# A change to a kernel

A Trainium2 kernel in Tile. Each change is traced through the code before it is run; then its result is given, and at the end why.

## The inputs

From the reference program:

~~~python
D_MODEL = 1024
BATCH = 1
SEQ = 256
DEPTH = 2
N_MIXERS = 4
HEAD_DIM = 64
N_HEADS_GROUP = D_MODEL // (N_MIXERS * HEAD_DIM)
GROUP_WIDTH = N_HEADS_GROUP * HEAD_DIM
MIX_WIDTH = N_MIXERS * GROUP_WIDTH
Q_BLK = 128
GRID_W = 64
NA_ROWS = 8
NA_COLS = 16
DIFF_QK_DIM = HEAD_DIM // 2
DIL_PATTERNS = ((128, 1), (512, 4), (2048, 16))
MLA_Q_RANK = D_MODEL // 4
MLA_KV_RANK = D_MODEL // 8
MLA_NOPE = HEAD_DIM
MLA_ROPE = HEAD_DIM // 2
MLA_V = HEAD_DIM
ROPE_THETA = 10000.0
T5_BUCKETS = 32
T5_MAX_DIST = 1024
T5_HEADS = 2 * N_HEADS_GROUP
D_FF = ((8 * D_MODEL + 3 * 256 - 1) // (3 * 256)) * 256
IN_WIDTH = 9 * GROUP_WIDTH + MLA_Q_RANK + MLA_KV_RANK + MLA_ROPE
EPS = 1e-6
SB_HEADS = D_MODEL // HEAD_DIM
SW_Q_HEADS = D_MODEL // HEAD_DIM
SW_KV_HEADS = max(1, SW_Q_HEADS // 8)
SW_GROUP = SW_Q_HEADS // SW_KV_HEADS
SW_IN = (SW_Q_HEADS + 2 * SW_KV_HEADS) * HEAD_DIM
WINDOW = 128
BLOCK = 128
ROPE_THETA_2 = 500000.0
ROT_DIM = HEAD_DIM // 4
N_MIXERS_2 = 2
def setup_inputs(seed=0):
    out = dict(first_inputs(seed))
    for name, value in second_inputs(seed + 1).items():
        if name != "x":
            out[name + "_2"] = value
    return out
def setup_inputs(seed=0):
    import zlib
    import numpy as np
    out = dict(_drawn_inputs(seed))
    spreads = {}
    factors = {'na_rpb': 3.742,
     'mla_q_norm': 8.0,
     'mla_kv_norm': 5.839,
     'norm_gains_2': 2.668,
     'sw_q_gain_2': 8.0,
     'sw_k_gain_2': 8.0,
     'sw_sinks_2': 125.171}
    for name, (base, spread) in spreads.items():
        noise = np.random.default_rng([zlib.crc32(name.encode()), seed]).standard_normal(out[name].shape)
        drawn = base * np.exp(spread * noise) if base else spread * noise
        out[name] = __import__('jax').numpy.asarray(drawn.astype(out[name].dtype))
    for name, factor in factors.items():
        out[name] = (out[name] * factor).astype(out[name].dtype)
    return out
~~~

## The kernel

This version passes the check below. Parts that the changes do not touch are left out, as marked.

~~~python
import math
from contextlib import ExitStack
import numpy as np
import concourse.bass as bass
import concourse.tile as tile
from concourse import mybir
from concourse._compat import with_exitstack
F32 = mybir.dt.float32
F32R = mybir.dt.float32r
BF16 = mybir.dt.bfloat16
I32 = mybir.dt.int32
AF = mybir.ActivationFunctionType
ALU = mybir.AluOpType
PSUM = bass.MemoryType.PSUM
D = 1024
S = 256
DEPTH = 2
NF = 22
DFF = NF * 128
# ... lines 20 to 39 stand in the diff
                for j in range(2):
                    add((tag, "v", j), name, idx, 4 * j, 4, vc, 256)
            else:
                c = qc if part == "q" else kc
                for j in range(2):
                    add((tag, part, j), name, idx, 0, 8, c + 128 * j, 128)
    for l in range(DEPTH):
        for j in range(4):
            add((("low", l), j), "w_in", (l,), 2 * j, 2, 2304, 416)
# ... lines 49 to 72 left out
C_ID = 0
C_NA = C_ID + 128
C_SW = C_NA + 64
C_NU = C_SW + 384
C_FL = C_NU + 128
# ... lines 78 to 84 left out
R_QG = 0
# ... lines 86 to 90 left out
R_SU = R_MK + 256
# ... lines 92 to 126 left out
def two_pi_parts():
    parts, rest = [], 2 * math.pi
    for _ in range(4):
        m, e = math.frexp(rest)
        part = math.ldexp(math.floor(m * 256), e - 8)
# ... lines 132 to 136 left out
def kernel_body(ctx: ExitStack, tc: tile.TileContext, x_in, wst, gains, rows, pos, rpb, t5, cst_in, out):
    nc = tc.nc
    PE, ACT, DVE, POOL = nc.tensor, nc.scalar, nc.vector, nc.gpsimd
    pc = ctx.enter_context(tc.tile_pool(name="const", bufs=1))
    wk = ctx.enter_context(tc.tile_pool(name="work", bufs=2))
    pp = ctx.enter_context(tc.tile_pool(name="psum", bufs=4, space=PSUM))
    units = weight_units()
    chunks = []
    at = 0
    slot = []
    for c0 in range(0, len(units), UNITS_PER_CHUNK):
        group = units[c0:c0 + UNITS_PER_CHUNK]
        o = 0
        for u in group:
            slot.append((len(chunks), o, u[4] * u[6]))
            o += u[4] * u[6]
        chunks.append((at, o))
        at += 128 * o
    index = {u[0]: n for n, u in enumerate(units)}
# ... lines 156 to 162 stand in the diff
        nc.sync.dma_start(out=t, in_=wst[off:off + 128 * n].rearrange("(p n) -> p n", p=128))
        raw[c] = t
    def split_piece(n):
        ch, o, w = slot[n]
        while done["load"] <= min(ch + RAW_BUFS - 1, len(chunks) - 1):
            load_chunk(done["load"])
            done["load"] += 1
        hi = wk.tile([128, w], F32R, name="wh", tag="wh", bufs=W_BUFS)
        lo = wk.tile([128, w], F32R, name="wl", tag="wl", bufs=W_BUFS)
        src = raw[ch][:, o:o + w]
        ACT.activation(out=hi, in_=src, func=AF.Copy)
        DVE.tensor_tensor(out=lo, in0=src, in1=hi.bitcast(F32), op=ALU.subtract)
        split[n] = (hi, lo)
        if n + 1 == len(slot) or slot[n + 1][0] != ch:
            del raw[ch]
    def ahead(n):
        while done["split"] <= min(n, len(units) - 1):
            split_piece(done["split"])
            done["split"] += 1
    def unit(key):
# ... lines 183 to 193 stand in the diff
    hh = pc.tile([128, 2, 8, 128], F32R, name="hh")
    hl = pc.tile([128, 2, 8, 128], F32R, name="hl")
    mhalf = pc.tile([128, 8], F32, name="mhalf")
    ident = cst[:, C_ID:C_ID + 128]
    flip = cst[:, C_FL:C_FL + 128]
# ... lines 199 to 205 left out
        return wk.tile([128, w], F32, name=name, tag=name, bufs=4)
    def gbank(name):
        return pp.tile([128, 512], F32, name=name, tag="g", bufs=4)
    def dbank(name):
        return pp.tile([128, 512], F32, name=name, tag="d", bufs=4)
    def bc(ap, shape):
        return ap.to_broadcast(shape)
    def rstd_of(v, w):
        y = small(8, "ry")
        POOL.tensor_tensor(out=y[:, :w], in0=v, in1=mhalf[:, :w], op=ALU.pow)
        t = small(8, "rt")
        DVE.tensor_tensor(out=t[:, :w], in0=y[:, :w], in1=y[:, :w], op=ALU.mult)
        DVE.tensor_tensor(out=t[:, :w], in0=t[:, :w], in1=v, op=ALU.mult)
        DVE.tensor_scalar(out=t[:, :w], in0=t[:, :w], scalar1=-0.5, scalar2=1.5, op0=ALU.mult, op1=ALU.add)
        z = small(8, "rz")
# ... lines 221 to 230 stand in the diff
            jk = wk.tile([128, 512], F32, name="junk", tag="t", bufs=3)
            ACT.activation(out=jk, in_=x[:, i, j * 512:(j + 1) * 512], func=AF.Square, accum_out=ss[:, j:j + 1])
        v = small(1, "sv")
# ... lines 234 to 253 stand in the diff
            DVE.tensor_tensor(out=x[:, i, sl], in0=ps, in1=x[:, i, sl], op=ALU.add)
        else:
            DVE.scalar_tensor_tensor(out=x[:, i, sl], in0=ps, scalar=scale, in1=x[:, i, sl], op0=ALU.mult, op1=ALU.add)
    def mm3(ps, lh, ll, rh, rl, first, last):
        PE.matmul(ps, lhsT=lh, rhs=rh, start=first, stop=False)
        PE.matmul(ps, lhsT=ll, rhs=rh, start=False, stop=False)
        PE.matmul(ps, lhsT=lh, rhs=rl, start=False, stop=last)
    def gemm_a(key, ps):
        wh, wl = unit(key)
        for k in range(8):
            sl = slice(k * 128, (k + 1) * 128)
            mm3(ps, wh[:, sl], wl[:, sl], hh[:, :, k, :], hl[:, :, k, :], k == 0, k == 7)
# ... lines 266 to 275 stand in the diff
                    k = u * nk + kk
                    sl = slice(kk * n, (kk + 1) * n)
# ... lines 278 to 295 stand in the diff
    def act_tiles():
        return (wk.tile([128, 256], F32R, name="ah", tag="ah", bufs=8),
                wk.tile([128, 256], F32R, name="al", tag="al", bufs=8))
# ... lines 299 to 331 stand in the diff
            if t < n:
                tasks[t][0]()
            fill()
            if 0 <= t - 1 < n:
                tasks[t - 1][1]()
            fill()
# ... lines 338 to 340 left out
    class Filler:
# ... lines 342 to 355 left out
        def until(self, mark):
            while mark not in self.seen:
                assert self.step(), mark
    def softmax_rows(ps, widths, t, mn, p, sm, bias, start=None):
        for b, (sl, bb) in enumerate(zip(widths, bias)):
            DVE.tensor_tensor_reduce(out=t[:, sl], in0=ps[:, sl], in1=bb, scale=-1.0,
                                     scalar=1e30 if start is None else start,
                                     op0=ALU.add, op1=ALU.min, accum_out=mn[:, b:b + 1])
            ACT.activation(out=p[:, sl], in_=t[:, sl], func=AF.Exp, scale=-1.0, bias=mn[:, b:b + 1],
                           accum_out=sm[:, b:b + 1])
    HALVES = (slice(0, 256), slice(256, 512))
# ... lines 367 to 389 stand in the diff
                for j in range(2):
                    yield from gemm_a((("mix", l, m), part, j), ps[:, j * 256:(j + 1) * 256])
                t = wk.tile([128, 2, 256], F32, name="qk", tag="qk", bufs=6)
                ACT.activation(out=t.rearrange("p a b -> p (a b)"), in_=ps, func=AF.Copy,
                               scale=scale if part == "q" else 1.0)
                store[m] = t
            ps = dbank("v")
            yield from gemm_b([(("mix", l, m), "v", j) for j in range(2)], [ps[:, 0:256], ps[:, 256:512]], 256, 4)
            t = wk.tile([128, 2, 256], F32, name="v", tag="v", bufs=3)
            ACT.activation(out=t.rearrange("p a b -> p (a b)"), in_=ps, func=AF.Copy)
            vt[m] = t
            yield ("qkv", m)
# ... lines 402 to 421 stand in the diff
            yield from qkv_fill(0, 0.125)
            yield from qkv_fill(2, 0.125)
            yield from out_fill()
        fill = Filler(all_fill())
        lows = [(("low", l), j) for j in range(4)]
# ... lines 427 to 429 left out
        def low(i):
            ps = dbank("low")
            for u, key in enumerate(lows):
                wh, wl = unit(key)
                for kk in range(2):
                    k = 2 * u + kk
                    sl = slice(kk * 416, (kk + 1) * 416)
# ... lines 437 to 443 stand in the diff
            ACT.activation(out=jk[:, 256:384], in_=ps[:, 256:384], func=AF.Square, accum_out=ss[:, 1:2])
            v = small(2, "sw")
            DVE.tensor_scalar(out=v[:, 0:1], in0=ss[:, 0:1], scalar1=1.0 / 256, scalar2=EPS, op0=ALU.mult, op1=ALU.add)
            DVE.tensor_scalar(out=v[:, 1:2], in0=ss[:, 1:2], scalar1=1.0 / 128, scalar2=EPS, op0=ALU.mult, op1=ALU.add)
            r = rstd_of(v, 2)
            c = wk.tile([128, 384], F32, name="cqn", tag="p", bufs=3)
            DVE.scalar_tensor_tensor(out=c[:, 0:256], in0=ps[:, 0:256], scalar=r[:, 0:1],
                                     in1=row[:, R_MQ + 256 * l:R_MQ + 256 * (l + 1)], op0=ALU.mult, op1=ALU.mult)
# ... lines 452 to 458 stand in the diff
                DVE.tensor_tensor(out=t[:, j], in0=src, in1=cs, op=ALU.mult)
            def four(ap):
                return ap.unsqueeze(1).to_broadcast([128, 4, 16])
            POOL.tensor_tensor(out=kc[:, :, 64:80], in0=four(t[:, 0, 0, :]), in1=four(t[:, 1, 1, :]), op=ALU.subtract)
            POOL.tensor_tensor(out=kc[:, :, 80:96], in0=four(t[:, 0, 1, :]), in1=four(t[:, 1, 0, :]), op=ALU.add)
            kcat.append(kc)
            return c
# ... lines 466 to 470 left out
        def up(i):
            ps = dbank("uq")
            wh, wl = unit((("uq", l), 0))
            for k in range(2):
                sl = slice(k * 384, (k + 1) * 384)
                mm3(ps[:, 0:384], cqh[:, i, k, :], cql[:, i, k, :], wh[:, sl], wl[:, sl], k == 0, k == 1)
            p2 = dbank("ukv")
            vh, vl = unit((("ukv", l), 0))
            mm3(p2, cqh[:, i, 2, :], cql[:, i, 2, :], vh, vl, True, True)
# ... lines 480 to 486 stand in the diff
            t = wk.tile([128, 2, 4, 2, 16], F32, name="rtq", tag="rtq", bufs=1)
            for j in range(2):
                cs = cst[:, C_RQ + 32 * i + 16 * j:C_RQ + 32 * i + 16 * j + 16]
                cs = cs.unsqueeze(1).unsqueeze(1).to_broadcast([128, 4, 2, 16])
                DVE.tensor_tensor(out=t[:, j], in0=q3[:, :, 64:96].rearrange("p h (a b) -> p h a b", a=2), in1=cs, op=ALU.mult)
            POOL.tensor_tensor(out=qc[:, :, 64:80], in0=t[:, 0, :, 0, :], in1=t[:, 1, :, 1, :], op=ALU.subtract)
            POOL.tensor_tensor(out=qc[:, :, 80:96], in0=t[:, 0, :, 1, :], in1=t[:, 1, :, 0, :], op=ALU.add)
# ... lines 494 to 496 left out
            qcat.append(qc)
        def cat_t(cat, store, hp):
            ps = gbank("tp")
            for h in range(2):
                for i in range(2):
                    o = (2 * h + i) * 128
                    PE.transpose(ps[0:96, o:o + 128], cat[i][:, 2 * hp + h, :], ident)
            t = wk.tile([128, 2, 256], F32, name="qk", tag="qk", bufs=6)
# ... lines 505 to 519 stand in the diff
            cat_t(kcat, kt, hp)
            fill(1)
        vt[3] = v3
        state = {}
        def scores(m, h, c=None):
            ps = gbank("s")
            for i in range(2):
                if m == 3:
                    q, k, pr = qt[3, h // 2][:, h % 2], kt[3, h // 2][:, h % 2], slice(0, 96)
# ... lines 529 to 536 left out
            if m == 3:
                DVE.tensor_reduce(out=mn, in_=ps.rearrange("p (a b) -> p a b", a=2), axis=mybir.AxisListType.X, op=ALU.max)
                DVE.tensor_scalar(out=mn, in0=mn, scalar1=-1.0, scalar2=None, op0=ALU.mult)
                for i in range(2):
                    ACT.activation(out=p[:, HALVES[i]], in_=ps[:, HALVES[i]], func=AF.Exp, bias=mn[:, i:i + 1],
                                   accum_out=sm[:, i:i + 1])
            else:
# ... lines 544 to 550 stand in the diff
                softmax_rows(ps, HALVES, t, mn, p, sm, bias)
            DVE.reciprocal(out=rc, in_=sm)
            return p, rc
        def transposes(p, name):
            ps = gbank(name)
# ... lines 556 to 559 left out
            pt = wk.tile([128, 512], F32, name="pt", tag="pt", bufs=2)
            ACT.activation(out=pt, in_=ps, func=AF.Copy)
            return pt
        def plain_head(m, h):
# ... lines 564 to 573 left out
            def s3():
                pt = state.pop((m, h))
# ... lines 576 to 587 left out
        def diff_head(h):
# ... lines 589 to 602 left out
            def s3():
                pt = state.pop((1, h))
# ... lines 605 to 619 left out
                    on = wk.tile([128, 512], F32, name="on", tag="p", bufs=3)
# ... lines 621 to 641 left out
        last = plain_head(0, 1)
# ... lines 643 to 645 left out
            diff_out()
        tasks[-1] = (s1, s2, s3b)
# ... lines 648 to 658 stand in the diff
            gen = gemm_b(keys, [ps[:, 0:256], ps[:, 256:512]], 256, 4)
            yield next(gen)
            yield next(gen)
            if g == 0:
                yield "tile0"
            yield from gen
            t = wk.tile([128, 2, 256], F32, name="v", tag="v", bufs=3)
            ACT.activation(out=t.rearrange("p a b -> p (a b)"), in_=ps, func=AF.Copy)
            vt[g] = t
            for part, store in (("q", qt), ("k", kt)):
                ps = dbank(part)
                for j in range(2):
                    yield from gemm_a((("sb", g), part, j), ps[:, j * 256:(j + 1) * 256])
                t = wk.tile([128, 2, 256], F32, name="qk", tag="qk", bufs=6)
                ACT.activation(out=t.rearrange("p a b -> p (a b)"), in_=ps, func=AF.Copy,
                               scale=0.125 if part == "q" else 1.0)
# ... lines 675 to 690 stand in the diff
                yield from group(g)
# ... lines 692 to 699 stand in the diff
            o = (h % 2) * 64
            pr = slice(o, o + 64)
            def s1():
                fill.until(("qkv", g))
                q, k = qt[g][:, h // 2], kt[g][:, h // 2]
                ps = gbank("z")
                PE.matmul(ps[:, 0:384], lhsT=identb, rhs=maskb, start=True, stop=False)
                PE.matmul(ps[:, 0:256], lhsT=k[pr, 0:128], rhs=q[pr, :], start=False, stop=False)
# ... lines 708 to 724 left out
            def s3():
                w = state.pop(n)
                if h % 2 == 0:
                    state["o"] = gbank("o")
                ps = state["o"]
                PE.matmul(ps[pr, 0:256], lhsT=vt[g][:, 0, h * 64:(h + 1) * 64], rhs=w[:, 0:256], start=True, stop=False)
                PE.matmul(ps[pr, 128:256], lhsT=vt[g][:, 1, h * 64:(h + 1) * 64], rhs=w[:, 256:384], start=False, stop=True)
                if h % 2 == 1:
                    a = act_tiles()
                    hilo(ps[:, 0:256], *a)
                    mix[n // 2] = a
# ... lines 736 to 748 stand in the diff
            ACT.activation(out=sq, in_=ps, func=AF.Square)
            ss = small(8, "ss8")
            DVE.tensor_reduce(out=ss[:, 0:n], in_=sq.rearrange("p i h d -> p (i h) d"), axis=mybir.AxisListType.X, op=ALU.add)
            DVE.tensor_scalar(out=ss[:, 0:n], in0=ss[:, 0:n], scalar1=1.0 / 64, scalar2=EPS, op0=ALU.mult, op1=ALU.add)
            r = rstd_of(ss[:, 0:n], n)
            y = wk.tile([128, 2, heads, 64], F32, name="qn", tag="p", bufs=3)
            for i in range(2):
                DVE.tensor_tensor(out=y[:, i], in0=ps[:, i], in1=r[:, i * heads:(i + 1) * heads].unsqueeze(2).to_broadcast([128, heads, 64]), op=ALU.mult)
            y3 = y.rearrange("p i h d -> p (i h) d")
            POOL.tensor_tensor(out=y3, in0=y3, in1=row[:, gcol:gcol + 64].unsqueeze(1).to_broadcast([128, n, 64]), op=ALU.mult)
            for i in range(2):
                y16 = y[:, i, :, 0:16].rearrange("p h (a b) -> p h a b", a=2)
                t = wk.tile([128, 2, heads, 2, 8], F32, name="rts", tag="rtq", bufs=1)
                for j in range(2):
                    POOL.tensor_tensor(out=t[:, j], in0=y16, in1=rope[:, i, j].unsqueeze(1).unsqueeze(1).to_broadcast([128, heads, 2, 8]), op=ALU.mult)
                POOL.tensor_tensor(out=y[:, i, :, 0:8], in0=t[:, 0, :, 0, :], in1=t[:, 1, :, 1, :], op=ALU.subtract)
                POOL.tensor_tensor(out=y[:, i, :, 8:16], in0=t[:, 0, :, 1, :], in1=t[:, 1, :, 0, :], op=ALU.add)
            return y
        def transposed(y):
            ps = gbank("tp")
            for j in range(2):
                for i in range(2):
                    PE.transpose(ps[:, (j * 2 + i) * 128:(j * 2 + i + 1) * 128],
                                 y[:, i, 2 * j:2 * j + 2, :].rearrange("p h d -> p (h d)"), ident)
            t = wk.tile([128, 2, 256], F32, name="qk", tag="qk", bufs=6)
            ACT.activation(out=t.rearrange("p a b -> p (a b)"), in_=ps, func=AF.Copy)
            return t
        def kv_fill():
# ... lines 777 to 779 left out
            yield next(gen)
            yield "tile0"
            yield from gen
            ps3 = ps.rearrange("p (i c) -> p i c", i=2)
            v = wk.tile([128, 2, 128], F32, name="v", tag="v", bufs=3)
            ACT.activation(out=v, in_=ps3[:, :, 128:256], func=AF.Copy)
            vv.append(v)
            y = normed(ps3[:, :, 0:128].rearrange("p i (h d) -> p i h d", h=2), 2, R_KG, "k")
# ... lines 788 to 827 stand in the diff
            g, h = divmod(n, 4)
            o = (h % 2) * 64
# ... lines 830 to 836 stand in the diff
                PE.matmul(ps[:, 256:384], lhsT=q[pr, 0:128], rhs=k[pr, 0:128], start=True, stop=True)
                t = wk.tile([128, 384], F32, name="t", tag="t", bufs=3)
                p = wk.tile([128, 384], F32, name="p", tag="p", bufs=3)
                mn, sm, rc, es = small(2, "mn"), small(2, "sm"), small(2, "rc"), small(2, "es")
                softmax_rows(ps, WID, t, mn, p, sm, [cst[:, C_SW:C_SW + 256], cst[:, C_SW + 256:C_SW + 384]],
                             start=nsink[:, n:n + 1])
                ACT.activation(out=es, in_=mn, func=AF.Exp, bias=row[:, R_SI + n:R_SI + n + 1])
                DVE.tensor_tensor(out=sm, in0=sm, in1=es, op=ALU.add)
                DVE.reciprocal(out=rc, in_=sm)
# ... lines 846 to 851 stand in the diff
                for c, src in enumerate((256, 0, 128)):
                    PE.transpose(ps[:, c * 128:(c + 1) * 128], p[:, src:src + 128], ident)
                pt = wk.tile([128, 384], F32, name="pt", tag="pt", bufs=2)
                ACT.activation(out=pt, in_=ps[:, 0:384], func=AF.Copy)
                state[n] = pt
            def s3():
                pt = state.pop(n)
# ... lines 859 to 872 left out
    def toeplitz(dst, h0, add):
        for h in range(4):
            t = wk.tile([128, 384], F32, name="hank", tag="t", bufs=3)
            POOL.dma_start(out=t, in_=bass.AP(t5.tensor, t5.offset + (h0 + h) * 511, [[1, 128], [1, 384]]))
            ps = gbank("flip")
            PE.matmul(ps[:, 0:384], lhsT=flip, rhs=t, start=True, stop=True)
            if add is None:
                ACT.activation(out=dst[:, h], in_=ps[:, 0:384], func=AF.Copy)
            else:
# ... lines 882 to 892 stand in the diff
        extra = []
        for c in (C_LC, C_SB):
            t = wk.tile([128, 384], F32, name="extra", tag="p", bufs=3)
            POOL.dma_start(out=t, in_=cst_in[:, c:c + 384])
            extra.append(t)
        toeplitz(bias_d, 0, None)
        toeplitz(bias_c, 4, extra[0])
        DVE.tensor_copy(out=maskb, in_=extra[1])
        DVE.tensor_copy(out=identb, in_=ident)
        DVE.tensor_scalar(out=nsink, in0=row[:, R_SI:R_SI + 16], scalar1=-1.0, scalar2=None, op0=ALU.mult)
        DVE.tensor_scalar(out=row[:, R_QG:R_QG + 64], in0=row[:, R_QG:R_QG + 64], scalar1=0.125, scalar2=None, op0=ALU.mult)
        for l in range(DEPTH):
            li = 0.8 - 0.6 * math.exp(-0.3 * l)
            v = row[:, R_LA + 128 * l:R_LA + 128 * (l + 1)].rearrange("p (a b d) -> p a b d", a=2, b=2)
            pr = pc.tile([128, 2, 32], F32, name=f"lp{l}")
            DVE.tensor_tensor(out=pr, in0=v[:, :, 0, :], in1=v[:, :, 1, :], op=ALU.mult)
            s2 = pc.tile([128, 2], F32, name=f"ls{l}")
            DVE.tensor_reduce(out=s2, in_=pr, axis=mybir.AxisListType.X, op=ALU.add)
            ACT.activation(out=s2, in_=s2, func=AF.Exp)
            DVE.tensor_tensor(out=lam[:, l:l + 1], in0=s2[:, 0:1], in1=s2[:, 1:2], op=ALU.subtract)
            DVE.tensor_scalar(out=lam[:, l:l + 1], in0=lam[:, l:l + 1], scalar1=li, scalar2=None, op0=ALU.add)
            sl = slice(R_SU + 64 * l, R_SU + 64 * (l + 1))
            DVE.tensor_scalar(out=row[:, sl], in0=row[:, sl], scalar1=1.0 - li, scalar2=None, op0=ALU.mult)
        pf = pc.tile([128, 2], F32, name="pf")
        DVE.tensor_copy(out=pf, in_=pi)
        ang = pc.tile([128, 2, 8], F32, name="ang")
        m = pc.tile([128, 2, 8], F32, name="angm")
        for i in range(2):
            DVE.tensor_scalar(out=ang[:, i], in0=cst[:, C_IF:C_IF + 8], scalar1=pf[:, i:i + 1], scalar2=None, op0=ALU.mult)
        magic = 1.5 * 2.0 ** 23
        for j, shift in ((0, 0.25), (1, 0.0)):
            DVE.tensor_scalar(out=m, in0=ang, scalar1=1.0 / (2 * math.pi), scalar2=shift, op0=ALU.mult, op1=ALU.add)
            DVE.tensor_scalar(out=m, in0=m, scalar1=magic, scalar2=None, op0=ALU.add)
            DVE.tensor_scalar(out=m, in0=m, scalar1=-magic, scalar2=-shift, op0=ALU.add, op1=ALU.add)
            a = pc.tile([128, 2, 8], F32, name=f"red{j}")
            for n, part in enumerate(two_pi_parts()):
                DVE.scalar_tensor_tensor(out=a, in0=m, scalar=-part, in1=ang if n == 0 else a, op0=ALU.mult, op1=ALU.add)
# ... lines 930 to 962 stand in the diff
    us = weight_units()
    for c0 in range(0, len(us), UNITS_PER_CHUNK):
        cols = []
        for _, name, idx, k0, nk, c, n in us[c0:c0 + UNITS_PER_CHUNK]:
            w = a[name][idx][k0 * 128:(k0 + nk) * 128, c:c + n]
            cols.append(w.reshape(nk, 128, n).transpose(1, 0, 2).reshape(128, nk * n))
        parts.append(np.concatenate(cols, axis=1).reshape(-1))
    gains = np.concatenate([
# ... lines 971 to 985 left out
def kernel(**inputs):
# ... lines 987 to 991 left out
    arrays, args = {}, []
    for name, v in layout(inputs).items():
        arrays[f"in_{name}_dram"] = v
        args.append(nc.dram_tensor(f"in_{name}_dram", v.shape, _mybir.dt.from_np(v.dtype), kind="ExternalInput").ap())
    for i, (shape, dtype) in enumerate(_OUTS):
        dt = _mybir.dt.from_np(np.dtype(dtype))
        args.append(nc.dram_tensor(f"out_{i}_dram", shape, dt, kind="ExternalOutput").ap())
# ... lines 999 to 1002 left out
~~~

## The check

Each version is built for the chip and then run in the instruction-level simulator with its race detector on. The run must end, and the outputs must be finite and agree with the reference within bounds. A version can fail by a data race, a semaphore race, a deadlock, NaN or inf, wrong values, a read of memory that it has not written, or a refusal by the build. The simulator fills memory that was never written with NaN and refuses most reads of bytes that still belong to an earlier tile. Tile gives a tile its slot at its first write; tiles of one tag take their slots in the order in which the code first writes them, while other ready work may be reordered; a deadlock over slots is found when the kernel is built. The race detector takes semaphore waits and drains, with what follows from them, as order. Queue order serves between TensorE's matmuls and transposes, except in the row-tile case below; on another engine it does not order a compute instruction's write after an earlier compute instruction's read, whatever the distance. It also counts as data races, when nothing orders them, two engines on one PSUM bank and 32-partition quadrant, reads included; two matmuls from different row tiles of one tiling mode into one bank and quadrant; and two Pool instructions in which different Q7 cores both read or both write the same 16 partitions, the cores being counted from each operand's start partition. A wait on an engine's compute instruction covers its earlier compute instructions. Most reads of SBUF or PSUM bytes last written under another tensor's name are refused, padding included.

## Change 1, to the kernel above

~~~diff
--- before.py
+++ after.py
@@ -20,20 +20,26 @@
 EPS = 1e-6
 NEG = -1e30
 STAGES = 99
-UNITS_PER_CHUNK = 3
+UNITS_PER_CHUNK = 2
 def weight_units():
     units = []
     def add(key, name, idx, k0, nk, c0, nc):
         units.append((key, name, idx, k0, nk, c0, nc))
     def ffn(tag, gate, up, down):
-        def gu(f):
+        def dn(f):
+            add((tag, "d", f), down[0], down[1], f, 1, 0, D)
+        for part, (name, idx, c) in (("g", gate), ("u", up)):
+            for j in range(2):
+                add((tag, part, "head", j), name, idx, 4 * j, 4, c, 256)
+        for f in range(2, NF):
             add((tag, "g", f), gate[0], gate[1], 0, 8, gate[2] + f * 128, 128)
+            if f == 3:
+                dn(0)
             add((tag, "u", f), up[0], up[1], 0, 8, up[2] + f * 128, 128)
-        gu(0)
-        for f in range(NF):
-            if f + 1 < NF:
-                gu(f + 1)
-            add((tag, "d", f), down[0], down[1], f, 1, 0, D)
+            if f >= 3:
+                dn(f - 2)
+        dn(NF - 2)
+        dn(NF - 1)
     def qkv(tag, name, idx, qc, kc, vc, first):
         for part in first:
             if part == "v":
@@ -156,7 +162,7 @@
     raw = {}
     split = {}
     done = {"load": 0, "split": 0}
-    RAW_BUFS, W_BUFS, AHEAD = 3, 6, 3
+    RAW_BUFS, W_BUFS, LIVE = 3, 7, 6
     def load_chunk(c):
         off, n = chunks[c]
         t = wk.tile([128, n], F32, name="raw", tag="raw", bufs=RAW_BUFS)
@@ -183,11 +189,10 @@
         n = index[key]
         ahead(n)
         return split[n]
-    def used(key):
-        n = index[key]
-        ahead(n + AHEAD)
     def free(key):
         del split[index[key]]
+        while len(split) < LIVE and done["split"] < len(units):
+            ahead(done["split"])
     cst = pc.tile([128, C_END], F32, name="cst")
     row = pc.tile([128, R_END], F32, name="row")
     x = pc.tile([128, 2, D], F32, name="x")
@@ -221,10 +226,13 @@
         DVE.tensor_tensor(out=z[:, :w], in0=y[:, :w], in1=t[:, :w], op=ALU.mult)
         return z[:, :w]
     gain_t = {}
-    def load_gain(n):
-        t = wk.tile([128, D], F32, name="gb", tag="gb", bufs=1)
-        POOL.dma_start(out=t, in_=gains[n:n + 1, :].broadcast_to([128, D]))
-        gain_t[n] = t
+    gain_n = [0]
+    def gains_to(n):
+        while gain_n[0] <= min(n, 10):
+            t = wk.tile([128, D], F32, name="gb", tag="gb", bufs=2)
+            POOL.dma_start(out=t, in_=gains[gain_n[0]:gain_n[0] + 1, :].broadcast_to([128, D]))
+            gain_t[gain_n[0]] = t
+            gain_n[0] += 1
     def x_rstd(i):
         ss = small(2, "ss")
         for j in range(2):
@@ -234,20 +242,40 @@
         DVE.tensor_tensor(out=v, in0=ss[:, 0:1], in1=ss[:, 1:2], op=ALU.add)
         DVE.tensor_scalar(out=v, in0=v, scalar1=1.0 / D, scalar2=EPS, op0=ALU.mult, op1=ALU.add)
         return rstd_of(v, 1)
-    def norm_tile(n, i):
+    xns = {}
+    def norm_pre(n, i):
         r = x_rstd(i)
-        g = gain_t[n]
         for j in range(2):
             xn = wk.tile([128, 512], F32, name="xn", tag="p", bufs=3)
             sl = slice(j * 512, (j + 1) * 512)
-            DVE.scalar_tensor_tensor(out=xn, in0=x[:, i, sl], scalar=r, in1=g[:, sl], op0=ALU.mult, op1=ALU.mult)
+            DVE.scalar_tensor_tensor(out=xn, in0=x[:, i, sl], scalar=r, in1=gain_t[n][:, sl], op0=ALU.mult, op1=ALU.mult)
+            xns[i, j] = xn
+        if i == 1:
+            del gain_t[n]
+            gains_to(n + 2)
+    def norm_post(i):
+        for j in range(2):
+            xn = xns.pop((i, j))
             ps = gbank("tp")
             for k in range(4):
                 PE.transpose(ps[:, k * 128:(k + 1) * 128], xn[:, k * 128:(k + 1) * 128], ident)
-            hv = hh[:, i, 4 * j:4 * j + 4, :].rearrange("p k t -> p (k t)")
-            lv = hl[:, i, 4 * j:4 * j + 4, :].rearrange("p k t -> p (k t)")
-            ACT.activation(out=hv, in_=ps, func=AF.Copy)
-            DVE.tensor_tensor(out=lv, in0=ps, in1=hv.bitcast(F32), op=ALU.subtract)
+            hilo(ps, hh[:, i, 4 * j:4 * j + 4, :].rearrange("p k t -> p (k t)"),
+                 hl[:, i, 4 * j:4 * j + 4, :].rearrange("p k t -> p (k t)"))
+    def finish(i, banks, scale, nxt):
+        for j in range(2):
+            residual(i, j, banks[i][j], scale)
+        if nxt == 4:
+            r = x_rstd(i)
+            for j in range(2):
+                sl = slice(j * 512, (j + 1) * 512)
+                DVE.scalar_tensor_tensor(out=x[:, i, sl], in0=x[:, i, sl], scalar=r, in1=gain_t[4][:, sl], op0=ALU.mult, op1=ALU.mult)
+            nxt = 5
+        if nxt is not None:
+            norm_pre(nxt, i)
+        else:
+            for j in range(2):
+                sl = slice(j * 512, (j + 1) * 512)
+                nc.sync.dma_start(out=out[0, i * 128:(i + 1) * 128, sl], in_=x[:, i, sl])
     def residual(i, j, ps, scale=None):
         sl = slice(j * 512, (j + 1) * 512)
         if scale is None:
@@ -266,10 +294,9 @@
             if k == 3:
                 yield
         free(key)
-        used(key)
         yield
-    def gemm_b(keys, outs, n, nk):
-        for i in range(2):
+    def gemm_b(keys, outs, n, nk, tiles=(0, 1)):
+        for i in tiles:
             for u, key in enumerate(keys):
                 wh, wl = unit(key)
                 for kk in range(nk):
@@ -278,18 +305,36 @@
                     mm3(outs[i], hh[:, i, k, :], hl[:, i, k, :], wh[:, sl], wl[:, sl], k == 0, k == 7)
                 if i == 1:
                     free(key)
-                    used(key)
                 yield
-    def rows_product(key, ah, al, banks, tiles=(0, 1), last_use=True, first=False, last=False):
+    def rows_product(key, ah, al, banks, tiles=(0, 1), first=False, last=False):
         wh, wl = unit(key)
         for i in tiles:
             tk = slice(i * 128, (i + 1) * 128)
             for j in range(2):
                 sl = slice(j * 512, (j + 1) * 512)
                 mm3(banks[i][j], ah[:, tk], al[:, tk], wh[:, sl], wl[:, sl], first, last)
-        if last_use:
+        if 1 in tiles:
             free(key)
-            used(key)
+    def rows_steps(keys, acts, scale, nxt):
+        banks = [[dbank("o") for _ in range(2)] for _ in range(2)]
+        n = len(keys)
+        for c in range(n - 3):
+            while acts(c) is None:
+                yield
+            for i in range(2):
+                rows_product(keys[c], *acts(c), banks, (i,), first=c == 0)
+                yield
+        for i in range(2):
+            for c in range(n - 3, n):
+                while acts(c) is None:
+                    yield
+                rows_product(keys[c], *acts(c), banks, (i,), last=c == n - 1)
+                yield
+            if i == 0:
+                finish(0, banks, scale, nxt)
+        if nxt is not None:
+            norm_post(0)
+        finish(1, banks, scale, nxt)
     def hilo(src, hi, lo):
         ACT.activation(out=hi, in_=src, func=AF.Copy)
         DVE.tensor_tensor(out=lo, in0=src, in1=hi.bitcast(F32), op=ALU.subtract)
@@ -299,33 +344,52 @@
     def drain(gen):
         for _ in gen:
             pass
-    def ffn(tag, gain, scale):
+    def ffn(tag, scale, nxt):
+        if tag == ("ffn", 0):
+            load_hank(1)
+        acts = {}
+        heads = [gbank("gu") for _ in range(2)]
         for i in range(2):
-            norm_tile(gain, i)
-        if gain + 1 < 11:
-            load_gain(gain + 1)
-        banks = [[dbank("d") for _ in range(2)] for _ in range(2)]
-        acts = {}
-        def down(f, tiles, last_use):
-            rows_product((tag, "d", f), *acts[f], banks, tiles, last_use, first=f == 0, last=f == NF - 1)
-            if last_use:
-                del acts[f]
-        for f in range(NF):
+            for part, c in (("g", 0), ("u", 256)):
+                drain(gemm_b([(tag, part, "head", j) for j in range(2)], {i: heads[i][:, c:c + 256]}, 256, 4, (i,)))
+            if i == 0:
+                norm_post(1)
+        sgs = []
+        for i in range(2):
+            sg = wk.tile([128, 256], F32, name="sg", tag="sg", bufs=2)
+            ACT.activation(out=sg, in_=heads[i][:, 0:256], func=AF.Silu)
+            DVE.tensor_tensor(out=sg, in0=heads[i][:, 256:512], in1=sg, op=ALU.mult)
+            sgs.append(sg)
+        order = [(tag, "d", f) for f in range(NF)]
+        down = rows_steps(order, lambda c: acts.get(c), scale, nxt)
+        def steps(n):
+            for _ in range(n):
+                next(down, None)
+        for f in range(2, NF):
             ps = gbank("gu")
             drain(gemm_a((tag, "g", f), ps[:, 0:256]))
+            if f == 2:
+                pt = gbank("aT")
+                for i in range(2):
+                    for g in range(2):
+                        PE.transpose(pt[:, g * 256 + i * 128:g * 256 + (i + 1) * 128], sgs[i][:, g * 128:(g + 1) * 128], ident)
+                for g in range(2):
+                    acts[g] = act_tiles()
+                    hilo(pt[:, g * 256:(g + 1) * 256], *acts[g])
+            if f == 3:
+                steps(2)
+            if f == 12 and tag == ("ffn", 0):
+                na_bias(1)
             drain(gemm_a((tag, "u", f), ps[:, 256:512]))
             sg = wk.tile([128, 256], F32, name="sg", tag="sg", bufs=2)
             ACT.activation(out=sg, in_=ps[:, 0:256], func=AF.Silu)
             DVE.tensor_tensor(out=sg, in0=ps[:, 256:512], in1=sg, op=ALU.mult)
             acts[f] = act_tiles()
             hilo(sg, *acts[f])
-            if 1 <= f < NF - 1:
-                down(f - 1, (0, 1), True)
-        down(NF - 2, (0, 1), True)
-        for i in range(2):
-            down(NF - 1, (i,), i == 1)
-            for j in range(2):
-                residual(i, j, banks[i][j], scale)
+            if 3 <= f < NF - 1:
+                steps(2)
+                acts.pop(f - 4, None)
+        drain(down)
     def pipeline(tasks, fill, after=None):
         n = len(tasks)
         for t in range(n + 2):
@@ -367,23 +431,30 @@
     def transposed_p(p, n):
         ps = gbank("pT")
         return ps
-    def first_attention(l, gain):
-        marks = {}
-        vt, qt, kt = {}, {}, {}
-        mix = {k: None for k in range(8)}
-        banks = []
-        na = wk.tile([128, 4, 6, 64], F32, name="na", tag="na", bufs=1)
+    na_t, hanks = {}, {}
+    def load_hank(l):
+        hanks[l] = []
         for h in range(4):
-            t = wk.tile([128, 6, 64], F32, name="hank", tag="t", bufs=3)
+            t = wk.tile([128, 6, 64], F32, name="hank", tag="cat", bufs=4)
             for rl in range(2):
                 POOL.dma_start(out=t[(1 - rl) * 64:(2 - rl) * 64],
                                in_=bass.AP(rpb.tensor, rpb.offset + ((l * 4 + h) * 15 + 5 - rl) * 127,
                                            [[1, 64], [127, 6], [1, 64]]))
+            hanks[l].append(t)
+    def na_bias(l):
+        na_t[l] = []
+        for h in range(4):
+            t = wk.tile([128, 6, 64], F32, name="na", tag="na", bufs=4)
             ps = gbank("flip")
-            PE.matmul(ps[:, 0:384], lhsT=flip, rhs=t.rearrange("p a b -> p (a b)"), start=True, stop=True)
-            DVE.tensor_tensor(out=na[:, h], in0=ps[:, 0:384].rearrange("p (a b) -> p a b", a=6),
+            PE.matmul(ps[:, 0:384], lhsT=flip, rhs=hanks[l][h].rearrange("p a b -> p (a b)"), start=True, stop=True)
+            DVE.tensor_tensor(out=t, in0=ps[:, 0:384].rearrange("p (a b) -> p a b", a=6),
                               in1=cst[:, C_NA:C_NA + 64].unsqueeze(1).to_broadcast([128, 6, 64]), op=ALU.add)
-        norm_tile(gain, 0)
+            na_t[l].append(t)
+    def first_attention(l, nxt):
+        marks = {}
+        vt, qt, kt = {}, {}, {}
+        mix = {k: None for k in range(8)}
+        na = na_t[l]
         def qkv_fill(m, scale):
             for part, store in (("q", qt), ("k", kt)):
                 ps = dbank(part)
@@ -402,20 +473,8 @@
         def out_fill():
             while mix[2] is None:
                 yield
-            banks.extend([[dbank("o") for _ in range(2)] for _ in range(2)])
-            for n, k in enumerate((6, 7, 2, 3, 0, 1, 4, 5)):
-                while mix[k] is None:
-                    yield
-                if n < 7:
-                    for i in range(2):
-                        rows_product((("wo", l), k), *mix[k], banks, (i,), i == 1, first=n == 0)
-                        yield
-                else:
-                    for i in range(2):
-                        rows_product((("wo", l), k), *mix[k], banks, (i,), i == 1, first=False, last=True)
-                        for j in range(2):
-                            residual(i, j, banks[i][j])
-                        yield
+            order = (6, 7, 2, 3, 0, 1, 4, 5)
+            yield from rows_steps([(("wo", l), k) for k in order], lambda c: mix[order[c]], None, nxt)
             yield "out"
         def all_fill():
             yield from qkv_fill(1, 32.0 ** -0.5)
@@ -437,7 +496,6 @@
                     mm3(ps[:, 0:416], hh[:, i, k, :], hl[:, i, k, :], wh[:, sl], wl[:, sl], k == 0, k == 7)
                 if i == 1:
                     free(key)
-                    used(key)
             ss = small(2, "ss")
             jk = wk.tile([128, 512], F32, name="junk", tag="t", bufs=3)
             ACT.activation(out=jk[:, 0:256], in_=ps[:, 0:256], func=AF.Square, accum_out=ss[:, 0:1])
@@ -452,7 +510,7 @@
             DVE.scalar_tensor_tensor(out=c[:, 256:384], in0=ps[:, 256:384], scalar=r[:, 1:2],
                                      in1=row[:, R_MK + 128 * l:R_MK + 128 * (l + 1)], op0=ALU.mult, op1=ALU.mult)
             kc = wk.tile([128, 4, 96], F32, name="kcat", tag="cat", bufs=4)
-            t = wk.tile([128, 2, 2, 16], F32, name="rt", tag="rt2", bufs=2)
+            t = wk.tile([128, 2, 2, 16], F32, name="rt", tag="rt2", bufs=1)
             src = ps[:, 384:416].rearrange("p (a b) -> p a b", a=2)
             for j in range(2):
                 cs = cst[:, C_RK + 32 * i + 16 * j:C_RK + 32 * i + 16 * j + 16].unsqueeze(1).to_broadcast([128, 2, 16])
@@ -480,7 +538,6 @@
             if i == 1:
                 free((("uq", l), 0))
                 free((("ukv", l), 0))
-                used((("ukv", l), 0))
             q3 = ps[:, 0:384].rearrange("p (h d) -> p h d", h=4)
             qc = wk.tile([128, 4, 96], F32, name="qcat", tag="cat", bufs=4)
             ACT.activation(out=qc[:, :, 0:64], in_=q3[:, :, 0:64], func=AF.Copy, scale=96.0 ** -0.5)
@@ -505,15 +562,16 @@
             ACT.activation(out=t[0:96].rearrange("p a b -> p (a b)"), in_=ps[0:96, :], func=AF.Copy)
             store[3, hp] = t
         c0 = low(0)
-        norm_tile(gain, 1)
-        load_gain(gain + 1)
+        norm_post(1)
+        c1 = low(1)
         low_t(0, c0)
-        c1 = low(1)
         fill(2)
         up(0)
         low_t(1, c1)
         fill(2)
         up(1)
+        if l == 0:
+            prepare_more()
         fill(3)
         for hp in range(2):
             cat_t(qcat, qt, hp)
@@ -544,7 +602,7 @@
                 t = wk.tile([128, 512], F32, name="t", tag="t", bufs=3)
                 if m == 0:
                     ps4 = ps.rearrange("p (i a b) -> p i a b", i=2, a=4)
-                    bias = [na[:, h, 2 - 2 * i:6 - 2 * i].rearrange("p a b -> p (a b)") for i in range(2)]
+                    bias = [na[h][:, 2 - 2 * i:6 - 2 * i].rearrange("p a b -> p (a b)") for i in range(2)]
                 else:
                     bt = bias_d if m == 1 else bias_c
                     bias = [bt[:, h, 128 - 128 * i:384 - 128 * i] for i in range(2)]
@@ -648,11 +706,10 @@
         tasks += [plain_head(0, h) for h in range(2, 4)] + [plain_head(2, h) for h in range(4)]
         pipeline(tasks, fill)
         fill.until("out")
-    def stick(gain):
+    def stick(nxt):
         vt, qt, kt = {}, {}, {}
         mix = [None] * 8
-        banks = []
-        norm_tile(gain, 0)
+        ACT.preload_act_table_set("natural_log_exp_and_others")
         def group(g):
             ps = dbank("v")
             keys = [(("sb", g), "v", j) for j in range(2)]
@@ -675,16 +732,7 @@
                 store[g] = t
             yield ("qkv", g)
         def out_fill():
-            banks.extend([[dbank("o") for _ in range(2)] for _ in range(2)])
-            for k in range(8):
-                while mix[k] is None:
-                    yield
-                for i in range(2):
-                    rows_product((("sbo",), k), *mix[k], banks, (i,), i == 1, first=k == 0, last=k == 7)
-                    if k == 7:
-                        for j in range(2):
-                            residual(i, j, banks[i][j])
-                    yield
+            yield from rows_steps([(("sbo",), k) for k in range(8)], lambda c: mix[c], None, nxt)
             yield "out"
         def all_fill():
             for g in range(4):
@@ -692,8 +740,7 @@
             yield from out_fill()
         fill = Filler(all_fill())
         fill.until("tile0")
-        norm_tile(gain, 1)
-        load_gain(gain + 1)
+        norm_post(1)
         state = {}
         def head(n):
             g, h = divmod(n, 4)
@@ -736,13 +783,11 @@
             return s1, s2, s3
         pipeline([head(n) for n in range(16)], fill)
         fill.until("out")
-    def window(gain):
-        qT = {}
+    def window(nxt):
+        qT, qn = {}, {}
         mix = [None] * 8
-        banks = []
         kT = []
         vv = []
-        norm_tile(gain, 0)
         def normed(ps, heads, gcol, name):
             n = 2 * heads
             sq = wk.tile([128, 2, heads, 64], F32, name="sq", tag="t", bufs=3)
@@ -788,40 +833,32 @@
             k4 = wk.tile([128, 2, 4, 64], F32, name="k4", tag="p", bufs=3)
             POOL.tensor_copy(out=k4.rearrange("p i (h c) d -> p (i h) c d", c=2),
                              in_=y.rearrange("p i h d -> p (i h) d").unsqueeze(2).to_broadcast([128, 4, 2, 64]))
-            yield
-            yield
-            kT.append(transposed(k4))
-            yield
+            kT.append(k4)
         def q_fill(g):
             ps = dbank("q")
             yield from gemm_b([(("sw", g), j) for j in range(2)], [ps[:, 0:256], ps[:, 256:512]], 256, 4)
-            y = normed(ps.rearrange("p (i h d) -> p i h d", i=2, h=4), 4, R_QG, "q")
-            return y
+            qn[g] = normed(ps.rearrange("p (i h d) -> p i h d", i=2, h=4), 4, R_QG, "q")
+            yield ("q", g)
         def out_fill():
-            banks.extend([[dbank("o") for _ in range(2)] for _ in range(2)])
-            for k in range(8):
-                while mix[k] is None:
-                    yield
-                for i in range(2):
-                    rows_product((("swo",), k), *mix[k], banks, (i,), i == 1, first=k == 0, last=k == 7)
-                    if k == 7:
-                        for j in range(2):
-                            residual(i, j, banks[i][j])
-                    yield
+            yield
+            yield
+            yield from rows_steps([(("swo",), k) for k in range(8)], lambda c: mix[c], None, nxt)
             yield "out"
         def all_fill():
             yield from kv_fill()
             for g in range(4):
-                y = yield from q_fill(g)
-                yield
-                yield
-                qT[g] = transposed(y)
-                yield ("q", g)
+                yield from q_fill(g)
             yield from out_fill()
+        def q_ready(g):
+            if g < 4 and g not in qT:
+                fill.until(("q", g))
+                qT[g] = transposed(qn.pop(g))
         fill = Filler(all_fill())
         fill.until("tile0")
-        norm_tile(gain, 1)
-        load_gain(gain + 1)
+        norm_post(1)
+        fill.until(("q", 1))
+        kT[0] = transposed(kT[0])
+        q_ready(0)
         state = {}
         WID = (slice(0, 256), slice(256, 384))
         def head(n):
@@ -830,7 +867,7 @@
             pr = slice(o, o + 64)
             kv = n // 8
             def s1():
-                fill.until(("q", g))
+                q_ready(g)
                 q, k = qT[g][:, h // 2], kT[0][:, kv]
                 ps = gbank("s")
                 PE.matmul(ps[:, 0:256], lhsT=q[pr, 128:256], rhs=k[pr, :], start=True, stop=True)
@@ -846,6 +883,8 @@
                 for b in range(2):
                     DVE.tensor_scalar(out=p[:, WID[b]], in0=p[:, WID[b]], scalar1=rc[:, b:b + 1], scalar2=None, op0=ALU.mult)
                 state[n] = p
+                if h == 3:
+                    q_ready(g + 1)
             def s2():
                 p = state[n]
                 ps = gbank("pT")
@@ -882,11 +921,17 @@
                 DVE.tensor_tensor(out=dst[:, h], in0=ps[:, 0:384], in1=add, op=ALU.add)
     def prepare():
         DVE.memset(mhalf, -0.5)
-        for i in range(2):
-            ACT.dma_start(out=x[:, i], in_=x_in[0, i * 128:(i + 1) * 128, :])
+        nc.sync.dma_start(out=x[:, 0], in_=x_in[0, 0:128, :])
+        ACT.dma_start(out=x[:, 1], in_=x_in[0, 128:256, :])
+        gains_to(1)
         ACT.dma_start(out=cst, in_=cst_in[:, 0:C_END])
-        load_gain(0)
         POOL.dma_start(out=row, in_=rows.broadcast_to([128, R_END]))
+        load_hank(0)
+        ahead(3)
+        norm_pre(0, 0)
+        norm_post(0)
+        norm_pre(0, 1)
+        na_bias(0)
     def prepare_more():
         pi = pc.tile([128, 2], I32, name="pi")
         POOL.dma_start(out=pi, in_=pos)
@@ -930,33 +975,20 @@
             pi32 = float(np.nextafter(np.float32(math.pi), np.float32(0)))
             DVE.tensor_scalar(out=a, in0=a, scalar1=pi32, scalar2=-pi32, op0=ALU.min, op1=ALU.max)
             ACT.activation(out=rope[:, :, j], in_=a, func=AF.Sin)
-    def final_norm(n):
-        for i in range(2):
-            r = x_rstd(i)
-            for j in range(2):
-                sl = slice(j * 512, (j + 1) * 512)
-                DVE.scalar_tensor_tensor(out=x[:, i, sl], in0=x[:, i, sl], scalar=r, in1=gain_t[n][:, sl], op0=ALU.mult, op1=ALU.mult)
-        load_gain(n + 1)
     with tc.manual_schedule():
         prepare()
-        ahead(2)
-        prepare_more()
         stages = []
         for l in range(DEPTH):
-            stages.append(lambda l=l: first_attention(l, 2 * l))
-            stages.append(lambda l=l: ffn(("ffn", l), 2 * l + 1, None))
-        stages.append(lambda: final_norm(4))
-        stages.append(lambda: ffn(("ffn2", 0, 0), 5, 0.5))
-        stages.append(lambda: stick(6))
-        stages.append(lambda: ffn(("ffn2", 0, 1), 7, 0.5))
-        stages.append(lambda: ffn(("ffn2", 1, 0), 8, 0.5))
-        stages.append(lambda: window(9))
-        stages.append(lambda: ffn(("ffn2", 1, 1), 10, 0.5))
-        for s in stages[:STAGES]:
-            s()
-        for i in range(2):
-            for j in range(2):
-                nc.sync.dma_start(out=out[0, i * 128:(i + 1) * 128, j * 512:(j + 1) * 512], in_=x[:, i, j * 512:(j + 1) * 512])
+            stages.append((first_attention, (l,), 2 * l + 1))
+            stages.append((ffn, (("ffn", l), None), 2 * l + 2))
+        stages.append((ffn, (("ffn2", 0, 0), 0.5), 6))
+        stages.append((stick, (), 7))
+        stages.append((ffn, (("ffn2", 0, 1), 0.5), 8))
+        stages.append((ffn, (("ffn2", 1, 0), 0.5), 9))
+        stages.append((window, (), 10))
+        stages.append((ffn, (("ffn2", 1, 1), 0.5), None))
+        for n, (f, args, nxt) in enumerate(stages[:STAGES]):
+            f(*args, nxt if n + 1 < STAGES else None)
 def layout(inputs):
     a = {k: np.asarray(v) for k, v in inputs.items()}
     parts = []
~~~

### Trace

1. The hunks in order.
 - Chunks shrink from 3 weight units to 2. The ffn units become four "head" units, then g/u from f=2 with d units between them.
 - `W_BUFS` 7, `LIVE` 6; `used` goes and `free` now refills.
 - Gains: tag "gb" has 2 slots and `gains_to`.
 - `norm_tile` splits into `norm_pre` (tag "p") and `norm_post` (g banks, `hh`, `hl`); `finish` is new.
 - `gemm_b` takes `tiles`; `rows_steps` is new, on four d banks.
 - `ffn` is rewritten: token-major heads, bank `pt`, `steps`.
 - `load_hank` uses tag "cat"; `na_bias` uses four "na" tiles.
 - `first_attention`: `low(1)` comes earlier, `prepare_more` moves inside, rt2 has one slot.
 - `stick` preloads an activation table.
 - `window`: `qn`, `q_ready`, later transposes.
 - `prepare` and the stage list are rebuilt.

2. SBUF space. Raw was 3 x 3072 x 4 = 36864 bytes and is 3 x 2048 x 4 = 24576, so -12288. wh and wl gain one 4096-byte slot each, +8192. "gb" gains +4096. The sum is 0. na stays at 6144 as four tiles of 1536; hank in "cat" is 1536, as kcat is; rt2 drops 256. The total falls by 256 bytes.

3. Does unit order match use order in ffn? Units: head g0, g1, u0, u1, g2, u2, g3, d0, u3, d1, g4, u4, d2, ..., g21, u21, d19, d20, d21. Use: heads; f=2 runs g2, u2; f=3 runs g3, `steps(2)`, u3, `steps(2)`. Each `steps(2)` is one c, since `rows_steps` yields once per tile. f=4 takes d2, f=20 takes d18, and `drain(down)` takes 19, 20, 21. They agree. The heads hold four units across both tiles and the final trio three; `free` tops up to six, with seven slots. The wo keys keep the previous order.

4. Raw: splitting chunk ch loads up to ch+2, which needs the slot of ch-1. All units of ch-1 were split earlier in unit order, so the slot returns. The host packing calls the same `weight_units()` and constant.

5. Head arithmetic. `gemm_b(..., {i: heads[i][:, c:c + 256]}, 256, 4, (i,))` gives k = 4u + kk from 0 to 7, starting at 0 and stopping at 7. The u group starts after g has ended in that bank; its start clears bits, not data, as the Trainium skill's PSUM page states, so g stays readable. `sgs[i]` is token-major; `pt[:, g * 256 + i * 128 ...]` receives its transposes, so `acts[g]` is feature by 256 tokens, the form `rows_product` slices with `ah[:, tk]`. The sg tag's two slots are held until f=2's transposes, which precede f=2's own sg.

6. In `hilo` for g=1, ACT reads `pt` while DVE may still read g=0 in the same bank. Tile serializes two engines on one bank of one tensor, so no collision is left.

7. g banks. heads[0], tp, tp, heads[1] make four, and slots are given at first write. At f=12 `ps` is half filled while `na_bias(1)` takes four flip banks. The fourth needs the first flip's slot, which DVE has read; slots come from a free pool, so `ps` need not give way. The hanks were loaded at ffn 0's start, after kcat and qcat were last read. Both partition halves are written before flip reads them.

8. `rows_steps`: c=0 has first; the last key has last, once per tile. `finish(0)` reads banks[0][*] while PE writes banks[1][*], which are other banks. All acts exist by then, so the attention tasks hold no "p" tile against the two xn. Then `norm_post(0)` consumes them before `finish(1)` writes two more. Those pass into the next stage: in attention c0 takes the third slot, then `norm_post(1)` frees two before c1. In ffn it comes between heads[0] and heads[1]; in stick and window after "tile0", which precedes any i=1 read of `hh`.

9. Gains. `gains_to(1)` loads 0 and 1. `norm_pre(0,1)` loads 2, and at n=3 gain 5 joins gain 4. ffn 1 has nxt=4: x is scaled by gain 4, then nxt=5 runs `norm_pre(5, i)`. After i=1, `gains_to(7)` loads 6 and 7 into slots whose readers have all been issued. n=10 is the last gain. The numbers match the old sequence, the old `final_norm` included. Stage argument counts fit each function.

10. Is a product of the moved `prepare_more` read too early? bias_d, bias_c, lam, nsink, scaled R_SU and R_QG, rope, maskb and identb serve scores, the diff heads, stick or window, all later. Fills before it are projections into d banks. `low` reads R_MQ and R_MK, which it does not alter. extra holds two "p" slots after c0 and c1 are transposed.

11. Window and "p" with three slots. `fill.until(("q", 1))` leaves k4, qn[0], qn[1]: exactly three, because the k row's y is released by the copy. Then k4 and qn[0] are transposed. In the pipeline, p(n), p(n-1) and qn[1] are live. Can qn[2] jam? q_fill(2) needs five steps; with three fills per trip it lands at t=1 after s2(0). Its DVE write waits for p(0), released by PE transposes in s2(0), whose operand was scaled earlier. PE does not wait on that DVE write, so it moves.

12. At t=3 Exp(3) waits for p(2) or qn[1]. PE transposes qn[1] after scores(3) without needing ACT, so a slot returns. The g banks then hold s(3), tp, perhaps an output bank, and pT(2): at most four. At t=3 q_fill(3) ends; qn[2], qn[3] and p(3) are live once s2(2) has freed p(2), and p(4) waits for s2(3), which sits later on PE but depends on nothing blocked. qn[2] goes at s1(7). Only if ten fill steps ran before s1(3) would three qn tiles starve p; the `Filler` call body is left out, and one step per call stays clear with three fills per trip.

13. qk needs kT plus four qT, five of six slots. The final output DMAs follow `residual` on x. `ACT.preload_act_table_set("natural_log_exp_and_others")` names a set that holds exp and ln, per the Trainium skill's ScalarE page; whether the builder offers the call is not shown.

14. Weighing: no certain fault was found. The riskiest new access is the first write of qn[2] and qn[3] in tag "p", closed by `qT[g] = transposed(qn.pop(g))` at h == 3 together with s2's transposes. Next are the flip banks at f=12. A pass is forecast, with a slot deadlock as the main remaining doubt.

Verdict before the run: it passes the check (chance of passing: 80 in 100).

### Result

The version passed the check.

## Why change 1 passed

A near version deadlocked:

~~~text
DeadlockException: Deadlock detected!
Tile wh_431 (needed by I-433, InstActivation from kernel.py::179) is waiting for a slot of tag 'wh' (without tag= or offset=, a tile's tag is its name) of pool 'work' (bufs=7); all of that tag's slots are held by hank_168, hank_173, wh_285, wh_295, wh_356, wh_410, wh_427.
Tile raw_565 (needed by I-566, InstDMACopy from kernel.py::169) is waiting for a slot of tag 'raw' (without tag= or offset=, a tile's tag is its name) of pool 'work' (bufs=3); all of that tag's slots are held by raw_283, raw_354, raw_425.
If the tiles on a line above must be live at the same time, raise bufs= for their tag or give some of them another tag.
[cut]
~~~

From that version to this one (the hunks that bear on the fault; one other is left out):

~~~diff
--- before.py
+++ after.py
@@ -346,4 +346,6 @@
             pass
     def ffn(tag, scale, nxt):
+        if tag == ("ffn", 0):
+            load_hank(1)
         acts = {}
         heads = [gbank("gu") for _ in range(2)]
@@ -377,4 +379,6 @@
             if f == 3:
                 steps(2)
+            if f == 12 and tag == ("ffn", 0):
+                na_bias(1)
             drain(gemm_a((tag, "u", f), ps[:, 256:512]))
             sg = wk.tile([128, 256], F32, name="sg", tag="sg", bufs=2)
@@ -428,27 +432,28 @@
         ps = gbank("pT")
         return ps
+    na_t, hanks = {}, {}
+    def load_hank(l):
+        hanks[l] = []
+        for h in range(4):
+            t = wk.tile([128, 6, 64], F32, name="hank", tag="cat", bufs=4)
+            for rl in range(2):
+                POOL.dma_start(out=t[(1 - rl) * 64:(2 - rl) * 64],
+                               in_=bass.AP(rpb.tensor, rpb.offset + ((l * 4 + h) * 15 + 5 - rl) * 127,
+                                           [[1, 64], [127, 6], [1, 64]]))
+            hanks[l].append(t)
+    def na_bias(l):
+        na_t[l] = []
+        for h in range(4):
+            t = wk.tile([128, 6, 64], F32, name="na", tag="na", bufs=4)
+            ps = gbank("flip")
+            PE.matmul(ps[:, 0:384], lhsT=flip, rhs=hanks[l][h].rearrange("p a b -> p (a b)"), start=True, stop=True)
+            DVE.tensor_tensor(out=t, in0=ps[:, 0:384].rearrange("p (a b) -> p a b", a=6),
+                              in1=cst[:, C_NA:C_NA + 64].unsqueeze(1).to_broadcast([128, 6, 64]), op=ALU.add)
+            na_t[l].append(t)
     def first_attention(l, nxt):
         marks = {}
         vt, qt, kt = {}, {}, {}
         mix = {k: None for k in range(8)}
-        na = []
-        hank = []
-        for hp in range(2):
-            t = wk.tile([128, 2, 6, 64], F32, name="hank", tag="wh", bufs=W_BUFS)
-            for rl in range(2):
-                for h in range(2):
-                    POOL.dma_start(out=t[(1 - rl) * 64:(2 - rl) * 64, h],
-                                   in_=bass.AP(rpb.tensor, rpb.offset + ((l * 4 + 2 * hp + h) * 15 + 5 - rl) * 127,
-                                               [[1, 64], [127, 6], [1, 64]]))
-            hank.append(t)
-        def na_bias():
-            for hp in range(2):
-                t = wk.tile([128, 2, 6, 64], F32, name="na", tag="na", bufs=2)
-                for h in range(2):
-                    ps = gbank("flip")
-                    PE.matmul(ps[:, 0:384], lhsT=flip, rhs=hank[hp][:, h].rearrange("p a b -> p (a b)"), start=True, stop=True)
-                    DVE.tensor_tensor(out=t[:, h], in0=ps[:, 0:384].rearrange("p (a b) -> p a b", a=6),
-                                      in1=cst[:, C_NA:C_NA + 64].unsqueeze(1).to_broadcast([128, 6, 64]), op=ALU.add)
-                na.append(t)
+        na = na_t[l]
         def qkv_fill(m, scale):
             for part, store in (("q", qt), ("k", kt)):
@@ -569,5 +574,4 @@
             prepare_more()
         fill(3)
-        na_bias()
         for hp in range(2):
             cat_t(qcat, qt, hp)
@@ -923,8 +927,10 @@
         ACT.dma_start(out=cst, in_=cst_in[:, 0:C_END])
         POOL.dma_start(out=row, in_=rows.broadcast_to([128, R_END]))
+        load_hank(0)
         ahead(3)
         norm_pre(0, 0)
         norm_post(0)
         norm_pre(0, 1)
+        na_bias(0)
     def prepare_more():
         pi = pc.tile([128, 2], I32, name="pi")
~~~

The tightest place in the near version is the split-weight tag. `free` refills `while len(split) < LIVE`, so six wh tiles may be live, and `W_BUFS` is 7.

In the near version `hank` was written with `tag="wh"`. Two of seven slots went to hank_168 and hank_173, leaving five for a prefetch of six. The message shows exactly that: two hanks and five wh tiles hold the tag, and wh_431, written by an InstActivation, waits. The hanks were read only by the `na_bias()` placed after `fill(3)`, behind `low` and `up`. Likely the blocked split held up the ACT work on which that later matmul depended. raw_565 likely waits in turn because the raw tiles still had pieces to be split.

Here `load_hank` uses `tag="cat", bufs=4`, and nothing but split weights takes wh slots. The cat tag is kept clear as well. Layer 0's four hanks are read by `na_bias(0)` at the end of `prepare`, before any kcat is written. Layer 1's are loaded when `ffn` starts, after layer 0's cat tiles have been read, and are read at `f == 12`, before layer 1's kcat.

The slot rule comes from the message and the code: a tag's tiles share its `bufs`.

The trace in hindsight. Step 3 decided it: "`free` tops up to six, with seven slots" is the margin that the near version spent on two hanks. Step 7 closed layer 1's use of the cat tag; `load_hank(0)` and its release by `na_bias(0)` were not followed.

Recounted: the space sum -12288 + 8192 + 4096 is 0, then -256 for rt2; d18 falls at f=20; kT and four qT take five of six qk slots.

Step 12 rested on the left-out `Filler` call and step 13 on an unshown builder call. The pass settles both for this build and simulator run: no slot deadlock in window, and the preload is accepted. A chip run is not shown (not run).

To carry over. When a prefetch keeps a fixed number of tiles of one tag live, add every other tile that borrows the tag, compare the sum with `bufs`, and find where each borrowed slot's last reader stands in issue order.
